# A change to a kernel

A Trainium2 kernel in Tile. Each change is traced through the code before it is run; then its result is given, and at the end why.

## The inputs

From the reference program:

~~~python
D_MODEL = 1024
BATCH = 1
SEQ = 256
DEPTH = 2
GRID_W = 64
CTX_LEN = 256
EPS = 1e-6
HEAD_DIM = 64
N_Q_HEADS = 8
N_KV_HEADS = 2
Q_PER_KV = N_Q_HEADS // N_KV_HEADS
ATTN_WIDTH = N_Q_HEADS * HEAD_DIM
KV_WIDTH = N_KV_HEADS * HEAD_DIM
WINDOW = 128
ATTN_BLOCK = 128
ROPE_THETA = 10000.0
AXIS_DIM = HEAD_DIM // 2
HG_HEADS = 4
HG_K = 64
HG_V = 64
HG_WIDTH = HG_HEADS * HG_V
HG_CHUNK = 64
GM_GROUPS = 4
GM_DIM = 64
GM_WIDTH = GM_GROUPS * GM_DIM
GM_CHUNK = 128
MIX_WIDTH = ATTN_WIDTH + HG_WIDTH + GM_WIDTH
IN_SPLITS = (ATTN_WIDTH, KV_WIDTH, KV_WIDTH, HG_WIDTH, HG_WIDTH, HG_WIDTH, HG_WIDTH, HG_WIDTH, GM_WIDTH, GM_WIDTH)
IN_WIDTH = ATTN_WIDTH + 2 * KV_WIDTH + 5 * HG_WIDTH + 2 * GM_WIDTH
FFN_DIM = 2816
N_EXPERTS = 8
TOP_K = 2
EXPERT_DIM = 3584
N_DENSE = (DEPTH + 1) // 2
N_MOE = DEPTH // 2
kernel_name = 'hybrid_hgrn2_swa_gmlp_moe_dit_block'
_drawn_inputs = setup_inputs
def setup_inputs(seed: int = 0) -> dict:
    key = jax.random.key(seed)
    ks = jax.random.split(key, 24)
    D = D_MODEL
    def nrm(k, shape, s):
        return jax.random.normal(k, shape, jnp.float32) * s
    return {
        'x': nrm(ks[0], (BATCH, SEQ, D), 1.0),
        'c': nrm(ks[1], (BATCH, D), 1.0),
        'ctx': nrm(ks[2], (BATCH, CTX_LEN, D), 1.0),
        'c_ctx': nrm(ks[3], (D,), 1.0),
        'w_ada': nrm(ks[4], (DEPTH, D, 6 * D), 0.5 * D ** -0.5),
        'b_ada': nrm(ks[5], (DEPTH, 6 * D), 0.02),
        'w_in': nrm(ks[6], (DEPTH, D, IN_WIDTH), D ** -0.5),
        'w_out': nrm(ks[7], (DEPTH, MIX_WIDTH, D), MIX_WIDTH ** -0.5),
        'q_norm_gain': 1.0 + nrm(ks[8], (DEPTH, HEAD_DIM), 0.02),
        'k_norm_gain': 1.0 + nrm(ks[9], (DEPTH, HEAD_DIM), 0.02),
        'attn_sink': nrm(ks[10], (DEPTH, N_Q_HEADS), 0.5),
        'hgrn_lower_bound': nrm(ks[11], (2, DEPTH, HG_WIDTH), 1.0),
        'hgrn_out_gain': 1.0 + nrm(ks[12], (DEPTH, HG_V), 0.02),
        'gmlp_w_s': nrm(ks[13], (DEPTH, GM_GROUPS, GM_CHUNK, GM_CHUNK), GM_CHUNK ** -0.5),
        'gmlp_b_s': 1.0 + nrm(ks[14], (DEPTH, GM_GROUPS, GM_CHUNK), 0.02),
        'gmlp_norm_gain': 1.0 + nrm(ks[15], (DEPTH, GM_WIDTH), 0.02),
        'ffn_w_gate': nrm(ks[16], (N_DENSE, D, FFN_DIM), D ** -0.5),
        'ffn_w_up': nrm(ks[17], (N_DENSE, D, FFN_DIM), D ** -0.5),
        'ffn_w_down': nrm(ks[18], (N_DENSE, FFN_DIM, D), FFN_DIM ** -0.5),
        'moe_router': nrm(ks[19], (N_MOE, D, N_EXPERTS), D ** -0.5),
        'moe_w_gate': nrm(ks[20], (N_MOE, N_EXPERTS, D, EXPERT_DIM), D ** -0.5),
        'moe_w_up': nrm(ks[21], (N_MOE, N_EXPERTS, D, EXPERT_DIM), D ** -0.5),
        'moe_w_down': nrm(ks[22], (N_MOE, N_EXPERTS, EXPERT_DIM, D), EXPERT_DIM ** -0.5),
    }
def setup_inputs(seed=0):
    import zlib
    import numpy as np
    out = dict(_drawn_inputs(seed))
    spreads = {}
    factors = {'q_norm_gain': 8.0,
     'k_norm_gain': 8.0,
     'attn_sink': 8.0,
     'hgrn_lower_bound': 3.62,
     'hgrn_out_gain': 8.0,
     'gmlp_b_s': 8.0,
     'gmlp_norm_gain': 8.0}
    for name, (base, spread) in spreads.items():
        noise = np.random.default_rng([zlib.crc32(name.encode()), seed]).standard_normal(out[name].shape)
        drawn = base * np.exp(spread * noise) if base else spread * noise
        out[name] = jnp.asarray(drawn.astype(out[name].dtype))
    for name, factor in factors.items():
        out[name] = (out[name] * factor).astype(out[name].dtype)
    return out
~~~

## The kernel

This version passes the check below. Parts that the changes do not touch are left out, as marked.

~~~python
from collections import deque
import numpy as np
from contextlib import ExitStack
import concourse.bass as bass
import concourse.tile as tile
from concourse import mybir
F32 = mybir.dt.float32
F32R = mybir.dt.float32r
U8 = mybir.dt.uint8
U32 = mybir.dt.uint32
I32 = mybir.dt.int32
AF = mybir.ActivationFunctionType
# ... lines 13 to 16 left out
P = 128
D = 1024
KD = 8
# ... lines 20 to 27 left out
LAT = (0, 1)
CTX = (2, 3)
TTS = (2, 3, 0, 1)
class Mem:
    def __init__(self):
        self.free = {4: deque(), 2: deque(), 1: deque()}
        self.used = {}
    def add(self, pool, kb, n, mark=""):
        self.free[kb].extend(pool.ring(1024 * kb, name=f"m{mark}{kb}_{i}") for i in range(n))
    def get(self, kb, shape, name, dt=F32):
        slot = self.free[kb].popleft()
        n = int(np.prod(shape[1:]))
        t = slot.tile([P, 256 * kb], dt, name=name)[:, :n]
        if len(shape) > 2:
            d = "abcd"[:len(shape) - 1]
            t = t.rearrange(f"p ({' '.join(d)}) -> p {' '.join(d)}", **{x: int(m) for x, m in zip(d, shape[1:])})
        self.used[id(t)] = kb, slot, t
        return t
    def room(self, kb, n):
        for _ in range(1 << 16):
            if len(self.free[kb]) >= n:
                return
            yield
        raise RuntimeError("no slot is ever freed")
    def put(self, *tiles):
        for t in tiles:
            kb, slot, _ = self.used.pop(id(t))
            self.free[kb].append(slot)
class Stream:
    def __init__(self, nc, plan, mem, raw, hl):
        self.nc, self.plan, self.mem = nc, plan, mem
# ... lines 59 to 64 left out
    def grow(self, raw, hl):
        free = self.mem.free[4]
        self.raw_free.extend(free.popleft() for _ in range(raw))
        self.hl_free.extend((free.popleft(), free.popleft()) for _ in range(hl))
    def close(self):
        for _, _, s in self.hl.values():
# ... lines 71 to 74 left out
    def load(self):
        while self.n_dma < len(self.plan) and self.raw_free:
            i = self.n_dma
            ap, w = self.plan[i]
            slot = self.raw_free.popleft()
            r = slot.tile([P, 1024], F32, name=f"raw{i}")
            self.raw[i] = r, slot
            self.nc.sync.dma_start(r[:, :w], ap)
            self.n_dma += 1
    def step(self):
# ... lines 85 to 89 left out
            self.hl[i] = [x.tile([P, 1024], F32R, name=f"{t}{i}") for x, t in zip(s, ("hi", "lo"))] + [s]
        h, l, _ = self.hl[i]
# ... lines 92 to 100 left out
        if self.part == 2 or whole:
# ... lines 102 to 104 left out
            self.raw_free.append(slot)
            self.load()
    def tick(self, n=1):
        for _ in range(n):
            if self.n_split < self.n_dma and (self.part or self.hl_free):
                self.step()
    def need(self, n=1):
        while self.n_done < self.n_out:
            self.hl_free.append(self.hl.pop(self.n_done)[2])
            self.n_done += 1
        while self.n_split < self.n_out + n:
            self.step()
        r = [self.hl[i][:2] for i in range(self.n_out, self.n_out + n)]
        self.n_out += n
        return r[0] if n == 1 else r
class Gen:
# ... lines 121 to 127 stand in the diff
        while gens:
            for g in list(gens):
                try:
                    next(g)
                except StopIteration:
                    gens.remove(g)
    @staticmethod
    def chain(*gens):
        for g in gens:
            yield from g
    @staticmethod
    def weave(*gens, n=8):
        gens = deque(gens)
        live = []
        while gens or live:
            while gens and len(live) < n:
                live.append(gens.popleft())
            for g in list(live):
                if next(g, Gen) is Gen:
# ... lines 147 to 152 stand in the diff
            yield
    def mm3(self, ps, lh, ll, rh, rl, start, stop):
        mm = self.nc.tensor.matmul
        i = mm(ps, lh, rh, start=start, stop=False, skip_group_check=True)
        mm(ps, ll, rh, start=False, stop=False, skip_group_check=True)
        mm(ps, lh, rl, start=False, stop=stop, skip_group_check=True)
        return i
    def small_rstd(self, ssq, inv, tag):
        nc, pl = self.nc, self.sm
        sh = list(ssq.shape)
        a, y, s, o = (pl.tile(sh, F32, tag=t, name=t, bufs=4) for t in ("rsa", "rsy", "rss", tag))
        nc.vector.tensor_scalar(a, ssq, inv, EPS, op0=ALU.mult, op1=ALU.add)
        self.act(y, a, AF.Ln)
        self.act(y, y, AF.Exp, scale=-0.5)
        nc.vector.tensor_tensor(s, y, y, op=ALU.mult)
        nc.vector.scalar_tensor_tensor(s, s, -0.5, a, op0=ALU.mult, op1=ALU.mult)
        nc.vector.scalar_tensor_tensor(o, s, 1.5, y, op0=ALU.add, op1=ALU.mult)
# ... lines 170 to 187 stand in the diff
        def ld(name, shape, src=None):
            t = cp.tile(shape, F32, name=name)
            nc.gpsimd.dma_start(t, A[name] if src is None else src)
            return t
        def bc(name, shape):
            ap = A[name]
            n = int(np.prod(shape[1:]))
            return ld(name, shape, bass.AP(tensor=ap.tensor, offset=ap.offset, ap=[[0, P], [1, n]]))
        self.bcol = ld("bcol", [P, 2, 48])
# ... lines 197 to 214 left out
        self.mods = [cp.tile([P, 48, 2], F32, name=f"mods{l}") for l in range(2)]
# ... lines 216 to 228 left out
        nc, mem = self.nc, self.mem
# ... lines 230 to 258 left out
    def ada_chunk(self, l, n, w=None):
        nc, mem = self.nc, self.mem
# ... lines 261 to 264 left out
        ps = self.psum("u")
# ... lines 266 to 274 left out
        yield from self.mem.room(2, 1)
        sb = mem.get(2, [P, 512], "adas")
        self.act(sb, ps, AF.Copy)
        self.done(ps)
        yield
        yield from self.avail("t")
# ... lines 281 to 285 left out
        m = self.mods[l][:, 4 * n:4 * n + 4, :]
        b = self.bcol[:, l, 4 * n:4 * n + 4]
        nc.vector.reduce_sum(m, p2.rearrange("p (c j r) -> p c r j", c=4, j=4)[:, :, 0:2, :], axis=AX.X)
        self.done(p2)
        nc.vector.tensor_tensor(m, m, b[:, :, None].to_broadcast([P, 4, 2]), op=ALU.add)
# ... lines 291 to 296 stand in the diff
        self.act(s, self.X[k], AF.Square)
        if k == 0:
            self.sq = s
        else:
            nc.vector.tensor_tensor(self.sq, self.sq, s, op=ALU.add)
            mem.put(s)
    def norm_mod(self, l, base):
        nc, mem = self.nc, self.mem
        X, mods, acc = self.X, self.mods[l], self.sq
        ps = self.psum("u")
        nc.tensor.matmul(ps, self.ones, acc, start=True, stop=True)
        a, y = mem.get(2, [P, T], "na"), mem.get(2, [P, T], "ny")
        nc.vector.tensor_scalar(a, ps, 1.0 / D, EPS, op0=ALU.mult, op1=ALU.add)
        self.done(ps)
        self.act(y, a, AF.Ln)
        self.act(y, y, AF.Exp, scale=-0.5)
        self.act(acc, y, AF.Square)
        nc.vector.scalar_tensor_tensor(a, a, -0.5, acc, op0=ALU.mult, op1=ALU.mult)
        nc.vector.scalar_tensor_tensor(y, a, 1.5, y, op0=ALU.add, op1=ALU.mult)
# ... lines 316 to 318 left out
        for k in range(KD):
            h = mem.get(4, [P, 2, T], f"hx{k}", F32R)
            self.hx.append(h)
            t = mem.get(2, [P, T], "nt")
            sl = [slice(256 * z, 256 * z + 256) for z in range(2)]
            sc = [mods[:, base + 8 + k, z:z + 1] for z in range(2)]
            sh = [mods[:, base + k, z:z + 1] for z in range(2)]
            if k % 2 == 0:
                for z, s in enumerate(sl):
                    nc.vector.scalar_tensor_tensor(t[:, s], X[k][:, s], sc[z], y[:, s], op0=ALU.mult, op1=ALU.mult)
                    self.act(h[:, 0, s], t[:, s], AF.Identity, bias=sh[z])
                for z, s in enumerate(sl):
                    nc.vector.scalar_tensor_tensor(h[:, 1, s], t[:, s], sh[z], h[:, 0, s].bitcast(F32),
                                                   op0=ALU.add, op1=ALU.subtract)
            else:
                nc.gpsimd.tensor_tensor(t, X[k], y, op=ALU.mult)
                for z, s in enumerate(sl):
                    self.act(t[:, s], t[:, s], AF.Identity, scale=sc[z], bias=sh[z])
                self.act(h[:, 0], t, AF.Copy)
                nc.vector.tensor_tensor(h[:, 1], t, h[:, 0].bitcast(F32), op=ALU.subtract)
# ... lines 339 to 345 stand in the diff
            tts = TTS if l == 0 or name in self.ALL1 else LAT
            ps, bank, first = {}, {}, None
            for tt in tts[::2]:
# ... lines 349 to 351 left out
            for kh in range(2):
                wh, wl = self.ws.need()
                wh, wl = (x.rearrange("p (k n) -> p k n", k=4) for x in (wh, wl))
                for tt in tts:
                    ts = slice(tt * P, tt * P + P)
                    for k in range(4):
# ... lines 358 to 360 left out
                                     kh == 1 and k == 3)
                        if new:
                            if tt % 2:
# ... lines 364 to 369 stand in the diff
                    self.ws.tick()
                    yield name
    def opened(self, name, l):
        st, mem = self.st, self.mem
        nq = 4 if l == 0 else 2
        if name == "gu":
            st["uv"] = [mem.get(4, [P, 2, 512], "uv") for _ in range(nq // 2)]
        elif name == "hff":
            st["k2"] = [mem.get(4, [P, 2, 512], "hk") for _ in range(2)]
# ... lines 379 to 382 left out
        elif name == "hi":
            st["v4"] = mem.get(4, [P, 4, 256], "hv")
        elif name == "hq":
            st["q4"] = mem.get(4, [P, 4, 256], "hq")
        elif name == "hg":
            st["gg"] = mem.get(4, [P, 4, 256], "hgg")
        elif name == "akv":
            st["kv"] = mem.get(4, [P, 4, 256], "akv")
        elif name == "aq0":
            st["aq"] = [mem.get(4, [P, 2, 512], "aq") for _ in range(nq // 2)]
    def uv(self, tt, h):
        return self.st["uv"][tt // 2][:, tt % 2, 256 * h:256 * h + 256]
    def aq(self, tt):
        return self.st["aq"][tt // 2][:, tt % 2]
    def silu(self, ps, o, c):
        nc = self.nc
        e = self.mem.get(1, [P, 256], "ge")
        self.act(e, ps, AF.Exp, scale=-1.0)
        nc.vector.tensor_scalar(e, e, BIG, None, op0=ALU.min)
        self.act(e, e, AF.Ln, bias=self.one)
        self.act(e, e, AF.Exp, scale=-1.0)
# ... lines 404 to 414 stand in the diff
        s = slice(256 * d, 256 * d + 256)
        e, g = mem.get(1, [P, 256], "ge"), mem.get(1, [P, 256], "gg")
        k = st["k", tt][:, s]
        self.act(e, ps, AF.Exp, scale=-1.0)
        nc.vector.tensor_scalar(e, e, BIG, None, op0=ALU.min)
        self.act(g, e, AF.Ln, bias=self.one)
        self.act(k, g, AF.Exp, scale=-1.0)
        nc.vector.tensor_tensor(k, k, e, op=ALU.mult)
        if l == 1:
            nc.vector.tensor_tensor(k, k, self.nlb[:, d], op=ALU.mult)
            nc.vector.tensor_tensor(e, e, self.lb1[:, d], op=ALU.mult)
            self.act(e, e, AF.Ln, bias=self.one)
            nc.vector.tensor_tensor(g, g, e, op=ALU.subtract)
        self.act(st["gh", tt][:, s], g, AF.Copy)
        nc.vector.tensor_tensor(st["gl", tt][:, s], g, st["gh", tt][:, s].bitcast(F32), op=ALU.subtract)
        mem.put(e, g)
    def evac_hi(self, l, tt, ps, name):
        v = self.st["v", tt] = self.st["v4"][:, tt]
        self.act(v, ps, AF.Copy)
# ... lines 434 to 436 left out
    def evac_hg(self, l, tt, ps, name):
        g = self.st["g", tt] = self.st["gg"][:, tt]
        self.silu(ps, g, 1.0)
        gv = g.rearrange("p (h d) -> p h d", h=4)
# ... lines 441 to 447 left out
        nc, st, mem = self.nc, self.st, self.mem
        gh, gl, k, v = (st[x, tt] for x in ("gh", "gl", "k", "v"))
        yield from self.avail("u")
        ps = self.psum("u")
# ... lines 452 to 458 left out
        self.act(kd, ps, AF.Exp, scale=-1.0)
# ... lines 460 to 477 left out
    def hgrn_step(self, d, tt, el):
        nc, st = self.nc, self.st
        kv = st["KV", tt][:, 2 * d:2 * d + 2]
        S = self.mem.get(1, [P, 2, P], f"S{d}")
        nc.gpsimd.memset(S, 0.0)
        prev = st.get(("S", d))
# ... lines 484 to 493 left out
    def hgrn_ctx_states(self):
        nc, st = self.nc, self.st
        E = {}
        for tt in CTX:
# ... lines 498 to 504 left out
            e = self.sm.tile([P, 4, 2], F32, tag="elc", name="elc", bufs=2)
            self.act(e, ps[:, :8].rearrange("p (a b) -> p a b", b=2), AF.Exp, scale=-1.0)
            self.done(ps)
# ... lines 508 to 515 left out
        for tt in CTX:
            self.mem.put(st["KV", tt])
    def hgrn_transposes(self, tt):
        nc, st = self.nc, self.st
        for kind in ("kf", "kb", "q"):
            yield from self.avail("t")
            ps = self.psum("t")
            src = st["q", tt] if kind == "q" else st["k", tt]
# ... lines 524 to 529 stand in the diff
            yield
    def hgrn_expo(self, tt, lv):
        nc, st = self.nc, self.st
        E = []
        for d in range(2):
            yield from self.avail("u")
# ... lines 536 to 542 left out
            yield from self.mem.room(2, 1)
            e = self.mem.get(2, [P, 2, 2, P], f"E{d}")
            self.act(e.rearrange("p l h t -> p h l t"), ps.rearrange("p (h l t) -> p h l t", h=2, l=2),
                     AF.Exp, scale=-1.0)
            self.done(ps)
            E.append(e)
        return E
    def hgrn_cum(self, tt, E):
        nc, st = self.nc, self.st
# ... lines 552 to 557 left out
    def hgrn_scores(self, tt):
        nc, st, mem = self.nc, self.st, self.mem
        yield from self.mem.room(2, 1)
        ST = st["ST", tt] = mem.get(2, [P, 2, 2, P], "ST")
        yield from self.mem.room(1, 1)
        ks = mem.get(1, [P, 256], "ks")
        dg = self.sm.tile([P, 4], F32, tag="dg", name="dg", bufs=2)
        nc.vector.tensor_tensor(ks, st["k", tt][:, :256], st["k", tt][:, 256:], op=ALU.add)
# ... lines 566 to 575 left out
        yield
        for n, lv in enumerate(order):
            if n < 3:
# ... lines 579 to 584 stand in the diff
                def v(x):
                    return x.rearrange("p (b c m) -> p b c m", c=2, m=m)
                e = [v(E[lv][d][:, j].rearrange("p h t -> p (h t)")) for d in range(2)]
                yield from self.mem.room(1, 2)
# ... lines 589 to 595 left out
                yield from self.avail("u", 2)
                pp = [self.psum("u") for _ in range(2)]
# ... lines 598 to 615 left out
    def hgrn_out(self, l, tt, Sin):
        nc, st, mem = self.nc, self.st, self.mem
# ... lines 618 to 635 left out
        ss = self.sm.tile([P, 4], F32, tag="hss", name="hss", bufs=2)
# ... lines 637 to 639 left out
        nc.vector.reduce_sum(ss, sq, axis=AX.X)
        rs = self.small_rstd(ss, 1.0 / 64, "hrs")
# ... lines 642 to 654 left out
    def hgrn(self, l):
        st, mem = self.st, self.mem
        st["Ss"] = []
        def states(tts, last):
            Sin = {}
            for d in range(2):
                for j, tt in enumerate(tts if d == 0 else tts[::-1]):
                    Sin[d, tt] = st.get(("S", d))
                    if j == 0 or not last:
                        self.hgrn_step(d, tt, st["el", d, tt])
            return Sin
        def outs(tts, Sin):
            return self.weave(*[self.hgrn_out(l, tt, [Sin[0, tt], Sin[1, tt]]) for tt in tts])
        if l == 0:
            yield from self.weave(self.hgrn_tile(2), self.hgrn_tile(3))
            mem.put(st["k2"][1])
            Sin = states(CTX, False)
            yield
            yield from self.weave(self.hgrn_tile(0), self.hgrn_tile(1), outs(CTX, Sin))
        else:
            yield from self.weave(self.hgrn_ctx_states(), self.hgrn_tile(0), self.hgrn_tile(1))
        mem.put(st["k2"][0])
        Sin = states(LAT, True)
        yield
        yield from outs(LAT, Sin)
        mem.put(st["v4"], st["q4"], st["gg"], *st["Ss"])
# ... lines 681 to 689 left out
    def attn_tables(self, l):
# ... lines 691 to 694 left out
        for ti in range(2):
            for z, g in enumerate((self.qgs, self.kg[:, l])):
# ... lines 697 to 699 left out
                gv = g.rearrange("p (a b c) -> p a b c", a=2, b=2)
                for b in range(2):
                    nc.vector.tensor_tensor(o[:, :, b], r[:, :, b], gv[:, :, 1 - b], op=ALU.mult)
    def attn_keys(self, l):
        nc, st, mem = self.nc, self.st, self.mem
        KT = st["KT"] = [mem.get(4, [P, 2, T], "KT", F32R) for _ in range(2)]
        ss = self.sm.tile([P, 4, 2], F32, tag="kss", name="kss")
        for tt in TTS:
            k = st["kv"][:, tt, :128].rearrange("p (h d) -> p h d", h=2)
            kk = mem.get(1, [P, 2, 64], "kk")
            nc.vector.tensor_tensor(kk, k, k, op=ALU.mult)
            nc.vector.reduce_sum(ss[:, tt, :], kk, axis=AX.X)
            mem.put(kk)
        rs = self.small_rstd(ss, 1.0 / 64, "krs")
        yield
        for tt in TTS:
            k = st["kv"][:, tt, :128].rearrange("p (h d) -> p h d", h=2)
            yield from self.mem.room(1, 1)
            kt = mem.get(1, [P, 2, 2, 64], "kk")
            kk, k2 = kt[:, 0], kt[:, 1]
            if tt in LAT:
                nc.vector.tensor_tensor(kk, k, self.rt[:, tt, 2][:, None, :].to_broadcast([P, 2, 64]), op=ALU.mult)
                self.swap_mul(k2, k, self.rt[:, tt, 3], 2)
                nc.vector.tensor_tensor(kk, kk, k2, op=ALU.add)
            else:
                nc.vector.tensor_tensor(kk, k, self.kg[:, l][:, None, :].to_broadcast([P, 2, 64]), op=ALU.mult)
            nc.vector.tensor_tensor(kk, kk, rs[:, tt, :, None].to_broadcast([P, 2, 64]), op=ALU.mult)
            yield from self.mem.room(2, 1)
            kd = mem.get(2, [P, 2, 2, 2, 64], "kdup", F32R)
            self.act(kd[:, 0], kk[:, :, None, :].to_broadcast([P, 2, 2, 64]), AF.Copy)
            nc.vector.tensor_tensor(kd[:, 1, :, 0], kk, kd[:, 0, :, 0].bitcast(F32), op=ALU.subtract)
            nc.vector.tensor_copy(kd[:, 1, :, 1], kd[:, 1, :, 0].bitcast(F32))
            yield
            yield from self.avail("t")
            ps = self.psum("t")
            for j in range(4):
                nc.tensor.transpose(ps[:, j * P:j * P + P],
                                    kd[:, j // 2, j % 2].rearrange("p a b -> p (a b)").bitcast(F32), self.ident)
            for z in range(2):
                self.act(KT[z][:, :, tt * P:tt * P + P], ps[:, 256 * z:256 * z + 256].rearrange("p (a b) -> p a b", a=2),
                         AF.Copy)
# ... lines 741 to 765 stand in the diff
            nc.vector.tensor_tensor(t1, q, self.rt[:, tt, 0][:, None, :].to_broadcast([P, 4, 64]), op=ALU.mult)
            self.swap_mul(t2, q, self.rt[:, tt, 1], 4)
            nc.vector.tensor_tensor(t1, t1, t2, op=ALU.add)
        else:
            nc.vector.tensor_tensor(t1, q, self.qgs[:, None, :].to_broadcast([P, 4, 64]), op=ALU.mult)
        nc.vector.tensor_tensor(t1, t1, rs, op=ALU.mult)
        yield from mem.room(4, 3)
        qt = mem.get(4, [P, 2, 512], "qt", F32R)
        qd, QT = qt[:, 0].rearrange("p (h z d) -> p h z d", h=4, z=2), qt[:, 1].rearrange("p (h t) -> p h t", h=4)
        self.act(qd[:, :, 0], t1, AF.Copy)
# ... lines 776 to 778 left out
        yield from self.avail("t")
        ps = self.psum("t")
        for j in range(4):
            nc.tensor.transpose(ps[:, j * P:j * P + P], qd[:, j].rearrange("p a b -> p (a b)").bitcast(F32), self.ident)
        self.act(QT, ps.rearrange("p (a b) -> p a b", a=4), AF.Copy)
        self.done(ps)
# ... lines 785 to 789 left out
        sm, nm, es = (self.sm.tile([P, 4], F32, tag=n, name=n, bufs=4) for n in ("asum", "anm", "aes"))
# ... lines 791 to 824 left out
        nc.vector.tensor_tensor(es, nm, self.sink[:, l, 4 * g:4 * g + 4], op=ALU.add)
        self.act(es, es, AF.Exp)
        nc.vector.tensor_tensor(es, es, sm, op=ALU.add)
        nc.vector.reciprocal(es, es)
        yield from self.mem.room(1, 1)
        o = mem.get(1, [P, 4, 64], "ao")
        nc.vector.tensor_tensor(o, po[:, :256].rearrange("p (h d) -> p h d", h=4),
                                es[:, :, None].to_broadcast([P, 4, 64]), op=ALU.mult)
        self.done(po)
        yield
        yield from self.avail("t")
# ... lines 836 to 841 left out
        yield
    def gmlp(self, l, tts):
        nc, st, mem = self.nc, self.st, self.mem
# ... lines 845 to 856 stand in the diff
            mem.put(sq)
            yield
        rs = self.small_rstd(ss[:, t0:t0 + n], 1.0 / 64, "grs")
        yield
        for tt in tts:
            g4 = self.uv(tt, 1).rearrange("p (g c) -> p g c", g=4)
            nc.vector.tensor_tensor(g4, g4, rs[:, tt - t0, :, None].to_broadcast([P, 4, 64]), op=ALU.mult)
            nc.vector.tensor_tensor(self.uv(tt, 1), self.uv(tt, 1), gm, op=ALU.mult)
            yield
            yield from self.avail("u")
            ps = self.psum("u")
            for g in range(4):
                cs = slice(64 * g, 64 * g + 64)
                nc.tensor.matmul(ps[:, cs], wt[:, g], self.uv(tt, 1)[:, cs], start=True, stop=True, skip_group_check=True)
            nc.vector.tensor_tensor(g4, ps[:, :256].rearrange("p (g c) -> p g c", g=4),
                                    self.bsT[:, l, :, None].to_broadcast([P, 4, 64]), op=ALU.add)
            self.done(ps)
            nc.vector.tensor_tensor(self.uv(tt, 0), self.uv(tt, 0), self.uv(tt, 1), op=ALU.mult)
            yield
            yield from self.avail("t")
            pt = self.psum("t")
            for j in range(2):
                nc.tensor.transpose(pt[:, j * P:j * P + P], self.uv(tt, 0)[:, j * P:j * P + P], self.ident)
            self.to_mix(6, tt, pt)
            yield
        mem.put(wt, gm, *st["uv"])
    def mixer(self, l, filler):
        mem = self.mem
        self.st = {}
        tts = TTS if l == 0 else LAT
        if l == 0:
            self.mix = self.mixt = [mem.get(4, [P, 2, T], "mix") for _ in range(4)]
        else:
            self.mixt = [mem.get(4, [P, 4, 256], "mix") for _ in range(2)]
# ... lines 891 to 928 stand in the diff
        for k in ks:
            if l == 0:
                t = mem.get(4, [P, 2, T], f"mx{k}", F32R)
                self.mxt.append(t)
            elif k % 2 == 0:
                t2 = mem.get(4, [P, 2, 2, 256], f"mx{k}", F32R)
                self.mxt.append(t2)
            m = self.mx[k] = t if l == 0 else t2[:, k % 2]
            s = self.mix[k // 2][:, k % 2]
            self.act(m[:, 0], s, AF.Copy)
            nc.vector.tensor_tensor(m[:, 1], s, m[:, 0].bitcast(F32), op=ALU.subtract)
    def out_proj0(self):
        for d in range(8):
# ... lines 942 to 944 left out
            for j, k in enumerate(self.KORD):
# ... lines 946 to 950 left out
    def residual(self, col, d, ps, square=True):
# ... lines 952 to 959 left out
    def ffn(self):
        nc, mem, hx = self.nc, self.mem, self.hx
# ... lines 962 to 1042 left out
        nc, mem = self.nc, self.mem
        ps = self.psum("u")
# ... lines 1045 to 1054 left out
    def router_scaled(self):
        nc = self.nc
        self.rsc = self.sm.tile([P, KD, 8], F32, tag="rsc", name="rsc", bufs=1)
        nc.vector.tensor_tensor(self.rsc, self.router, self.mods[1][:, 32:40, 0:1].to_broadcast([P, KD, 8]), op=ALU.mult)
        ps = self.psum("t")
        for k in range(KD):
            self.mm(ps, ps[:, :8], self.mods[1][:, 24 + k, 0:1].to_broadcast([P, P]), self.router[:, k], k == 0, k == 7)
        self.shr = self.sm.tile([P, 8], F32, tag="shr", name="shr", bufs=1)
        nc.vector.tensor_copy(self.shr, ps[:, :8])
        self.done(ps)
    def moe_prep(self, ga, sh, sc):
        nc, sm, mem, xt = self.nc, self.sm, self.mem, self.xt
# ... lines 1067 to 1069 left out
        ss, lg = t_("mss", [P, 2]), t_("lg", [P, 2, 8])
# ... lines 1071 to 1075 left out
        rs = []
# ... lines 1077 to 1081 left out
        for tt in LAT:
# ... lines 1083 to 1118 left out
        chain = nc.vector.tensor_copy(rk, pr[:, :24].rearrange("p (a b) -> p a b", a=3))
# ... lines 1120 to 1130 left out
        for tt in LAT:
# ... lines 1132 to 1141 left out
        nc, mem = self.nc, self.mem
        oh = mem.get(4, [P, 2, ne, P], "oh", F32R)
        for tt in LAT:
# ... lines 1145 to 1183 left out
        nc, mem = self.nc, self.mem
        (xh, xl), ohT, gs, done = xg
        py = [self.psum("mm") for i in range(2)]
# ... lines 1187 to 1234 left out
        for tt in LAT:
# ... lines 1236 to 1250 left out
    def moe_rest_expert(self, one):
        nc, A, mem = self.nc, self.A, self.mem
        cols = [self.sm.tile([P, 2, 8], F32, tag=f"col{i}", name=f"col{i}", bufs=1) for i in range(3)]
# ... lines 1254 to 1284 left out
    def plan(self):
        A = self.A
# ... lines 1287 to 1310 left out
    def done(self, *banks):
        for b in banks:
            self.banks[self.kind[id(b)]].append(b)
    def avail(self, kind, n=1):
        for _ in range(1 << 16):
            if len(self.banks[kind]) >= n:
                return
            yield
        raise RuntimeError("no bank is ever freed")
    def mm(self, bank, out, lhsT, rhs, start, stop):
        i = self.nc.tensor.matmul(out, lhsT, rhs, start=start, stop=stop, skip_group_check=True)
        if start and id(bank) in self.last:
            self.after(i, self.last[id(bank)])
        self.last[id(bank)] = i
    def ada(self, chunks):
        for l, n in chunks:
            yield from self.ada_chunk(l, n)
    def build(self):
        nc, tc, A = self.nc, self.tc, self.A
        with ExitStack() as ctx:
            cp = ctx.enter_context(tc.tile_pool(name="const", bufs=1))
            self.sm = ctx.enter_context(tc.tile_pool(name="small", bufs=2))
# ... lines 1333 to 1337 left out
            ps = ctx.enter_context(tc.tile_pool(name="ps", bufs=1, space=PSUM))
# ... lines 1339 to 1344 left out
            self.sil = cp.tile([P, KD, 32], F32, name="sil")
# ... lines 1346 to 1349 left out
            self.ws.load()
            w += [self.ada_load(0, n) for n in (1, 3)]
            nc.gpsimd.memset(self.sil, 0.0)
            self.act(self.sil[:, :, 0:2], cT, AF.Silu)
            self.load_consts(cp)
            self.lnexp()
# ... lines 1356 to 1359 left out
            for i, n in enumerate((0, 2, 1, 3)):
                self.run(self.ada_chunk(0, n, w[i]))
                if i == 1:
                    for _ in range(4):
                        next(nm)
            self.run(nm)
            mem.put(*self.Xt)
            self.load_masks()
            def filler0():
# ... lines 1369 to 1377 stand in the diff
            if self.dbg: self.dbg_mix("mix0")
            if self.stop == "mix0": return c1.close()
# ... lines 1380 to 1402 stand in the diff
                yield
                yield from self.out_early(rows["ga"])
# ... lines 1405 to 1409 left out
            mem.free[2].clear()
            mem.free[1].clear()
            c1.close()
            more = ctx.enter_context(tc.tile_pool(name="more", bufs=1, side="right"))
            mem.add(more, 4, N4B, "x")
            self.ws.grow(RAW2 - RAW1, SP2 - SP1)
            self.ws.load()
# ... lines 1417 to 1428 left out
    def moe_layer(self):
        nc, tc, mem = self.nc, self.tc, self.mem
# ... lines 1431 to 1434 left out
        for e in range(0, NE, 2):
            bg = self.moe_gather(e + 2, 2, 0, xg, *srg) if e + 2 < NE else iter(())
            for i, _ in enumerate(self.chain(self.moe_expert(xg[e], self.ws.need),
# ... lines 1438 to 1441 left out
            for _ in bg:
                pass
# ... lines 1444 to 1449 left out
        for tt in LAT:
            for z in range(2):
                s = slice(512 * z, 512 * z + 512)
                self.nc.sync.dma_start(self.out[tt * P:tt * P + P, s], self.xt[tt][:, s])
# ... lines 1454 to 1461 stand in the diff
    Mf = np.zeros((P, 8, P), np.float32)
    Mb = np.zeros((P, 8, P), np.float32)
    mask = np.zeros((P, 7, P), np.float32)
    for lv in range(7):
# ... lines 1466 to 1468 left out
        Mf[:, lv] = np.where(right, (r >= mid) & (r <= j), (r > j) & (r < mid))
        Mb[:, lv] = np.where(right, (r >= mid) & (r < j), (r >= j) & (r < mid))
# ... lines 1471 to 1473 left out
    rev = np.stack([r > j, r < j], 1).astype(np.float32)
    band = np.zeros((P, 2, P), np.float32)
    band[:, 0] = np.where(j <= r, 0.0, NEG)
    band[:, 1] = np.where(j >= r, 0.0, NEG)
    pos = np.arange(256)
    inv = (10000.0 ** (-np.arange(0, 32, 2, dtype=np.float32) / 32)).astype(np.float32)
    ar = (pos // 64).astype(np.float32)[:, None] * inv
    ac = (pos % 64).astype(np.float32)[:, None] * inv
    cos = np.concatenate([np.cos(ar), np.cos(ar), np.cos(ac), np.cos(ac)], 1)
    sin = np.concatenate([-np.sin(ar), np.sin(ar), -np.sin(ac), np.sin(ac)], 1)
    rope = np.stack([cos, sin], 1).reshape(2, P, 2, 64).transpose(1, 0, 2, 3)
    f = lambda a: np.ascontiguousarray(a, dtype=np.float32)
    return dict(Mf=f(Mf), Mb=f(Mb), lmask=f(mask), rev=f(rev), band=f(band),
                rope=f(rope), ident=np.eye(P, dtype=np.float32),
                iota=f(np.broadcast_to(np.arange(256), (P, 256))),
                tri=f(r < j))
def _layout(inp):
    g = {k: np.asarray(v) for k, v in inp.items()}
    c = np.ascontiguousarray
    d = _consts()
    xc = np.concatenate([g["x"][0], g["ctx"][0]], 0)
    d["xT"] = c(xc.T.reshape(KD, P, T).transpose(1, 0, 2))
# ... lines 1496 to 1505 stand in the diff
    d["w_out0"] = c(w[0].reshape(KD, P, KD, P).transpose(2, 1, 0, 3))
    d["w_out1"] = c(w[1].reshape(KD, P, 2, 512)[list(Gen.KORD)].reshape(4, 2, P, 2, 512).transpose(3, 0, 2, 1, 4))
    gu = np.stack([g["ffn_w_gate"][0], g["ffn_w_up"][0]], 0)
    d["ffn_gu"] = c(gu.reshape(2, KD, P, 22, P).transpose(3, 0, 2, 1, 4))
    d["ffn_d"] = c(g["ffn_w_down"][0].reshape(2, 11, P, 8, P).transpose(0, 3, 2, 1, 4))
    for n, s in (("moe_g", "moe_w_gate"), ("moe_u", "moe_w_up")):
        d[n] = c(g[s][0].reshape(NE, 4, 2, P, 7, 512).transpose(0, 4, 1, 3, 2, 5))
    d["moe_d"] = c(g["moe_w_down"][0].reshape(NE, 28, P, D))
    d["router"] = c(g["moe_router"][0].reshape(KD, P, NE).transpose(1, 0, 2))
# ... lines 1515 to 1519 left out
def kernel(**inputs):
# ... lines 1521 to 1524 left out
    A = {}
    for n, a in arrays.items():
        A[n] = nc.dram_tensor("in_" + n, a.shape, mybir.dt.from_np(a.dtype), kind="ExternalInput").ap()
# ... lines 1528 to 1532 left out
~~~

## The check

Each version is built for the chip and then run in the instruction-level simulator with its race detector on. The run must end, and the outputs must be finite and agree with the reference within bounds. A version can fail by a data race, a semaphore race, a deadlock, NaN or inf, wrong values, a read of memory that it has not written, or a refusal by the build. The simulator fills memory that was never written with NaN and refuses most reads of bytes that still belong to an earlier tile. Tile gives a tile its slot at its first write; tiles of one tag take their slots in the order in which the code first writes them, while other ready work may be reordered; a deadlock over slots is found when the kernel is built.

## Change 1, to the kernel above

~~~diff
--- before.py
+++ after.py
@@ -121,7 +121,7 @@
     def __init__(self, tc, A, out):
         self.tc, self.nc, self.A, self.out = tc, tc.nc, A, out
         self.dbg = self.stop = self.table = None
-        self.gelus = []
+        self.others, self.exps = [], []
     @staticmethod
     def run(*gens):
         gens = [g for g in gens if g is not None]
@@ -147,6 +147,11 @@
                     live.remove(g)
                 else:
                     yield
+    @staticmethod
+    def slowly(g, n):
+        for _ in g:
+            for _ in range(n + 1):
+                yield
     def ticking(self, g, n=1):
         for _ in g:
             self.ws.tick(n)
@@ -170,18 +175,21 @@
         return o
     def act(self, out, in_, func, **kw):
         i = self.nc.scalar.activation(out, in_, func, **kw)
-        if func in (AF.Exp, AF.Ln) and self.table is not None:
+        if func in (AF.Exp, AF.Ln):
             self.after(i, self.table)
-        elif func == AF.Gelu:
-            self.gelus.append(i)
+            self.exps.append(i)
+        elif func in (AF.Gelu, AF.Silu):
+            for e in self.exps:
+                self.after(i, e)
+            self.others.append(i)
         return i
     def after(self, a, b):
         self.tc.add_manual_dep(a.ins, b.ins.name, NOSYNC, reason="order")
     def lnexp(self):
         t = self.nc.scalar.preload_act_table_set(LNEXP)
-        for g in self.gelus:
+        for g in self.others:
             self.after(t, g)
-        self.gelus = []
+        self.others, self.exps = [], []
         self.table = t
     def load_consts(self, cp):
         nc, A = self.nc, self.A
@@ -291,6 +299,42 @@
         if 2 <= n < 4 or 8 <= n < 10:
             nc.vector.tensor_scalar(m, m, 1.0, None, op0=ALU.add)
         yield
+    def ada_columns(self):
+        nc, mem, A = self.nc, self.mem, self.A
+        sil = []
+        for z in range(2):
+            yield from mem.room(4, 3)
+            t = mem.get(4, [P, D], "silb")
+            nc.gpsimd.dma_start(t, bass.AP(tensor=A["crow"].tensor, offset=A["crow"].offset + D * z, ap=[[0, P], [1, D]]))
+            self.act(t, t, AF.Silu)
+            sil.append(t)
+        yield from mem.room(4, 2)
+        junk = mem.get(4, [P, D], "junk")
+        todo = [(0, i) for i in range(40, 48)] + [(1, i) for i in range(48)]
+        w = {}
+        def load(i):
+            w[i] = mem.get(4, [P, D], "adat")
+            nc.sync.dma_start(w[i], A["w_adaT"][todo[i][0], todo[i][1]])
+        for i, (l, c) in enumerate(todo):
+            if i not in w:
+                yield from mem.room(4, 1)
+                load(i)
+            if i + 1 < len(todo) and mem.free[4]:
+                load(i + 1)
+            yield
+            zs = 2 if l == 0 or c < 16 else 1
+            for z in range(zs):
+                nc.vector.scalar_tensor_tensor(junk, w[i], 1.0, sil[z], op0=ALU.mult, op1=ALU.mult,
+                                               accum_out=self.mods[l][:, c, z:z + 1])
+            mem.put(w.pop(i))
+            if c % 8 == 7:
+                m = self.mods[l][:, c - 7:c + 1, :zs]
+                b = self.bcol[:, l, c - 7:c + 1]
+                nc.vector.tensor_tensor(m, m, b[:, :, None].to_broadcast([P, 8, zs]), op=ALU.add)
+                if c in (15, 39):
+                    nc.vector.tensor_scalar(m, m, 1.0, None, op0=ALU.add)
+            yield
+        mem.put(junk, *sil)
     def square(self, k):
         nc, mem = self.nc, self.mem
         s = mem.get(2, [P, T], "nsq")
@@ -339,7 +383,7 @@
             mem.put(t)
             yield
         mem.put(y)
-    COLS = ("gu", "gv", "hff", "hfb", "hq", "hi", "hg", "akv", "aq0", "aq1")
+    COLS = ("hff", "hfb", "hq", "hi", "hg", "akv", "aq0", "aq1", "gu", "gv")
     ALL1 = ("hff", "hfb", "hi", "akv")
     def proj(self, l):
         for name in self.COLS:
@@ -364,6 +408,8 @@
                                 self.after(i, first)
                             first = i
                     if kh == 1:
+                        while len(self.mem.free[1]) < 2:
+                            yield name
                         getattr(self, "evac_" + name[:2])(l, tt, ps[tt], name)
                         if tt in bank:
                             self.done(bank[tt])
@@ -404,11 +450,9 @@
         nc.vector.scalar_tensor_tensor(o, ps, c, e, op0=ALU.mult, op1=ALU.mult)
         self.mem.put(e)
     def evac_gu(self, l, tt, ps, name):
-        self.act(self.uv(tt, 0), ps, AF.Gelu)
+        self.act(self.uv(tt, 0), ps, AF.Copy)
     def evac_gv(self, l, tt, ps, name):
-        self.act(self.uv(tt, 1), ps, AF.Gelu)
-        if tt == 1:
-            self.lnexp()
+        self.act(self.uv(tt, 1), ps, AF.Copy)
     def evac_hf(self, l, tt, ps, name):
         nc, st, mem = self.nc, self.st, self.mem
         d = name == "hfb"
@@ -524,6 +568,7 @@
             o = 256 if kind == "kb" else 0
             for hp in range(2):
                 nc.tensor.transpose(ps[:, hp * P:hp * P + P], src[:, o + hp * P:o + hp * P + P], self.ident)
+            yield from self.mem.room(1, 1)
             t = st[kind + "T", tt] = self.mem.get(1, [P, 256], "T" + kind)
             self.act(t, ps[:, :256], AF.Copy)
             self.done(ps)
@@ -579,6 +624,7 @@
                 E[order[n + 1]] = yield from self.hgrn_expo(tt, order[n + 1])
                 yield
             if lv == 6:
+                yield from mem.room(1, 2)
                 self.hgrn_cum(tt, E[6])
             for j in range(2 if lv < 6 else 1):
                 m = 64 >> (lv + j)
@@ -741,25 +787,25 @@
             self.done(ps)
             mem.put(kt, kd)
             yield
-    def attn_qstats(self, tts):
+    def attn_qstats(self, tts, g):
         nc, st = self.nc, self.st
-        ss = self.sm.tile([P, 4, 8], F32, tag="qss", name="qss")
+        ss = self.sm.tile([P, 4, 4], F32, tag="qss", name="qss")
         for tt in tts:
-            yield from self.mem.room(2, 1)
-            t = self.mem.get(2, [P, 8, 64], "aqs")
-            self.act(t, self.aq(tt).rearrange("p (h d) -> p h d", h=8), AF.Square)
+            yield from self.mem.room(1, 1)
+            t = self.mem.get(1, [P, 4, 64], "aqs")
+            self.act(t, self.aq(tt)[:, 256 * g:256 * g + 256].rearrange("p (h d) -> p h d", h=4), AF.Square)
             nc.vector.reduce_sum(ss[:, tt], t, axis=AX.X)
             self.mem.put(t)
             yield
         t0, n = min(tts), len(tts)
-        rs = self.small_rstd(ss[:, t0:t0 + n], 1.0 / 64, "qrs")
+        rs = self.small_rstd(ss[:, t0:t0 + n], 1.0 / 64, f"qrs{g}")
         for i in range(n):
-            st["qrs", t0 + i] = rs[:, i]
+            st["qrs", t0 + i, g] = rs[:, i]
         yield
     def attn_tile(self, l, tt, g):
         nc, st, mem = self.nc, self.st, self.mem
         q = self.aq(tt)[:, 256 * g:256 * g + 256].rearrange("p (h d) -> p h d", h=4)
-        rs = st["qrs", tt][:, 4 * g:4 * g + 4, None].to_broadcast([P, 4, 64])
+        rs = st["qrs", tt, g][:, :, None].to_broadcast([P, 4, 64])
         yield from self.mem.room(1, 2)
         t1, t2 = mem.get(1, [P, 4, 64], "aq1"), mem.get(1, [P, 4, 64], "aq2")
         if tt in LAT:
@@ -845,12 +891,17 @@
         yield from self.mem.room(2, 1)
         wt = mem.get(2, [P, 4, P], "wsT")
         nc.gpsimd.dma_start(wt, self.A["wsT"][l])
+        yield from mem.room(1, 1)
         gm = mem.get(1, [P, 256], "gmg")
         ap = self.A["gmlp_norm_gain"]
         nc.gpsimd.dma_start(gm, bass.AP(tensor=ap.tensor, offset=ap.offset + 256 * l, ap=[[0, P], [1, 256]]))
         t0, n = min(tts), len(tts)
+        for uv in st["uv"]:
+            self.act(uv, uv, AF.Gelu)
+        self.lnexp()
         ss = self.sm.tile([P, 4, 4], F32, tag="gss", name="gss")
         for tt in tts:
+            yield from mem.room(1, 1)
             sq = mem.get(1, [P, 256], "gsq")
             self.act(sq, self.uv(tt, 1), AF.Square)
             nc.vector.reduce_sum(ss[:, tt], sq.rearrange("p (g c) -> p g c", g=4), axis=AX.X)
@@ -891,38 +942,34 @@
             self.mix = [self.mixt[i // 2][:, 2 * (i % 2):2 * (i % 2) + 2] for i in range(4)]
         self.mx, self.mxt = {}, []
         self.attn_tables(l)
-        gm, hg = self.gmlp(l, tts), self.hgrn(l)
+        gm, hg = self.flagged("gm", self.gmlp(l, tts)), self.flagged("hg", self.hgrn(l))
+        at0 = self.chain(self.attn_keys(l), self.attn_qstats(tts, 0),
+                         self.weave(*[self.attn_tile(l, tt, 0) for tt in tts], n=3))
+        at1 = self.chain(self.attn_qstats(tts, 1), self.weave(*[self.attn_tile(l, tt, 1) for tt in tts], n=3))
         sides = []
         prev = None
-        def advance(n):
-            for s, r in list(sides):
-                for _ in range(n * r):
+        starts = dict(hi=(hg, 2), aq0=(at0, 1))
+        def advance():
+            for s, n in list(sides):
+                for _ in range(n):
                     if next(s, self) is self:
-                        sides.remove((s, r))
+                        sides.remove((s, n))
                         break
         for name in self.proj(l):
             if name != prev:
-                if prev == "gv":
-                    sides.append((gm, 1))
+                if prev in starts:
+                    sides.append(starts[prev])
                 if prev == "hfb" and l == 1:
                     mem.put(self.lbt)
-                if prev == "hq":
-                    for _ in gm:
-                        pass
-                    sides = []
-                if prev == "hi":
-                    sides.append((hg, 2))
                 prev = name
-            advance(1)
+            advance()
         mem.put(*self.hx)
-        at = self.chain(self.attn_keys(l), self.attn_qstats(tts),
-                        self.weave(*[self.attn_tile(l, tt, g) for g in range(2) for tt in tts], n=3))
-        self.st["late"] = self.chain(*[s for s, _ in sides])
-        self.run(self.flagged(self.st["late"]), at, filler)
+        rest = [s for s, _ in sides if s is not at0]
+        self.run(*rest, gm, self.chain(at0, at1), filler)
         mem.put(self.st["kv"], *self.st["aq"], *self.st["KT"], self.rt)
-    def flagged(self, g):
+    def flagged(self, name, g):
         yield from g
-        self.st["done"] = True
+        self.st["done", name] = True
     KORD = (6, 7, 4, 5, 0, 1, 2, 3)
     def split_mix(self, l, ks):
         nc, mem = self.nc, self.mem
@@ -1369,9 +1416,8 @@
                 yield from self.ada([(0, n) for n in range(4, 8)])
                 yield from mem.room(4, 10)
                 self.load_X()
-                yield from self.ada([(0, n) for n in range(8, 12)])
+                yield from self.ada([(0, n) for n in range(8, 10)])
                 self.lower_bound()
-                yield from self.ada([(1, n) for n in range(0, 4)])
             self.mixer(0, self.ticking(filler0()))
             self.split_mix(0, self.KORD)
             mem.put(*self.mixt)
@@ -1380,23 +1426,21 @@
             self.run(self.out_proj0())
             if self.dbg: self.dbg_x("x1")
             self.run(self.norm_mod(0, 24))
-            self.run(self.ffn())
+            self.run(self.ffn(), self.slowly(self.ada_columns(), 1))
             if self.dbg: self.dbg_x("x2")
             if self.stop == "ffn0": return c1.close()
             self.lnexp()
             self.run(self.norm_mod(1, 0))
             self.tokens()
+            self.router_scaled()
             rows = {}
             def filler1():
-                yield from self.ada([(1, n) for n in range(4, 12)])
                 for c, n in ((16, "ga"), (24, "sh"), (32, "sc"), (40, "gf")):
                     yield from mem.room(4, 4)
                     yield from self.avail("t", 2)
                     rows[n] = self.rows_of(c, n)
                     yield
-                yield from self.avail("t")
-                self.router_scaled()
-                while "done" not in self.st:
+                while ("done", "hg") not in self.st or ("done", "gm") not in self.st:
                     yield
                 yield from mem.room(4, 8)
                 self.split_mix(1, self.KORD[:4])
@@ -1454,8 +1498,8 @@
 RAW1, SP1 = 3, 2
 RAW2, SP2 = 16, 5
 PRE = 2
-N4, N2, N1 = 31, 12, 34
-N4B = 14
+N4, N2, N1 = 34, 12, 22
+N4B = 11
 def _consts():
     t = np.arange(P)
     r, j = t[:, None], t[None, :]
@@ -1496,10 +1540,12 @@
     cc = np.stack([g["c"][0], g["c_ctx"]], 1)
     d["cT"] = c(cc.reshape(KD, P, 2).transpose(1, 0, 2))
     d["w_ada"] = c(g["w_ada"].reshape(2, 4, 2, P, 12, 512).transpose(0, 4, 1, 3, 2, 5))
+    d["w_adaT"] = c(g["w_ada"].reshape(2, D, 48, P).transpose(0, 2, 3, 1))
+    d["crow"] = c(np.stack([g["c"][0], g["c_ctx"]], 0))
     d["bcol"] = c(g["b_ada"].reshape(2, 48, P).transpose(2, 0, 1))
     o = dict(aq=(0, 512), ak=(512, 640), av=(640, 768), hq=(768, 1024), hff=(1024, 1280), hfb=(1280, 1536),
              hi=(1536, 1792), hg=(1792, 2048), gu=(2048, 2304), gv=(2304, 2560))
-    cols = np.concatenate([np.arange(*o[n]) for n in ("gu", "gv", "hff", "hfb", "hq", "hi", "hg", "ak", "av", "aq")])
+    cols = np.concatenate([np.arange(*o[n]) for n in ("hff", "hfb", "hq", "hi", "hg", "ak", "av", "aq", "gu", "gv")])
     w = g["w_in"][:, :, cols]
     d["w_in"] = c(w.reshape(2, 2, 4, P, 10, 256).transpose(0, 4, 1, 3, 2, 5))
     w = g["w_out"]
~~~

### Trace

1. The hunks in order.
   - `__init__`: `gelus` becomes `others, exps`.
   - `slowly`: passes n+1 yields for each step of a generator.
   - `act`/`lnexp`: order-only edges among Exp/Ln, the preload, and Gelu/Silu.
   - `ada_columns`: new. It takes 4 KiB slots "silb"×2, "junk" and "adat", reads DRAM `crow` and `w_adaT`, and writes `mods`.
   - `COLS` is reordered, and `proj` gains a wait for two 1 KiB slots.
   - `evac_gu/gv`: Copy instead of Gelu.
   - `room(1, …)` calls are added in `hgrn_transposes`, `hgrn_scores` and `gmlp`.
   - `attn_qstats` works per g, with tags `qss` and `qrs0/1`.
   - `gmlp` applies Gelu to the whole `uv` and then calls `lnexp`.
   - `mixer` gets a new schedule and flags named "gm" and "hg".
   - `filler0` and `filler1` lose ada chunks, and `router_scaled` moves earlier.
   - N4 goes 31→34, N1 34→22, N4B 14→11. `_layout` adds two arrays and reorders `cols`.

2. Can `self.after(i, self.table)` meet `table = None` now that the guard is gone? In `build` the first activation is `self.act(self.sil[:, :, 0:2], cT, AF.Silu)`, then `load_consts`, then `self.lnexp()`. The visible Exp/Ln users (`norm_mod`, evacuations, attention) come later. The first Silu finds `exps` empty. The printed order supplies the table before the first Exp.

3. Can the new edges close a cycle? `for e in self.exps: self.after(i, e)` points to instructions already issued. `lnexp` points the preload at earlier Gelus and Silus, and later Exps point at that preload. Every edge runs backward in written order, as slot reuse does. Could an Exp run under a Silu table in `ffn`? The Trainium skill's page on activation LUTs says a compiler pass puts a load before every activation that needs one. The values do not depend on these edges.

4. `ada_columns`, layout. `w_adaT` is `reshape(2, D, 48, P).transpose(0, 2, 3, 1)`, so `[l, c]` is [128, 1024] with entry [p, d] = w_ada[l, d, 128c+p]. `sil[z]` is row z of `crow` on every partition through step 0; z=0 is c and z=1 is c_ctx, as in `cT`. The sum along the free axis is column c of the modulation, with shape [P, 1] in `mods[l][:, c, z:z+1]`. All SBUF operands start at partition 0, 4 KiB each. `junk` is overwritten each time, in order on the vector engine under Tile's tracking.

5. Bias and the +1. For c=47, l=0: columns 40..47 receive `bcol[:, 0, 40:48]`. For l=1, c=15 adds 1 to columns 8..15, and c=39 to 32..39. The old code added 1 for n=2,3 (columns 8..15) and n=8,9 (32..39). These agree, and layer 0 column 39 is still done by `filler0` with `range(8, 10)`.

6. For l=1, c≥16 only z=0 is written. Who reads z=1? `norm_mod(1, 0)` reads columns 0..15 at both z, and those are written. `router_scaled` uses `0:1`. `rows_of` lies in left-out lines, so no fault is shown there.

7. Are `mods[0]` columns 40..47 written before `ffn` reads them? They come first in `todo`. Each column costs two generator yields, doubled by `slowly(…, 1)`: 8 × 2 × 2 = 32 rounds, plus any wait in `room(4, 3)`. All 56 columns take about 224 rounds. The yields and first residual of `ffn` are left out. The plan layout puts 11 gate/up blocks ahead of the first down half, so the window looks sufficient, but the deciding lines are hidden.

8. Slots in `ada_columns`: three resident plus one or two "adat". Trip i=0: `i not in w`, `room(4, 1)`, load 0, then load 1 only if a slot is free. In a middle trip the prefetch is already in `w`. In the last, i=55, no prefetch is made. `mem.put(w.pop(i))` comes after the reads. The prefetch could take a slot that `ffn` wants; the `ffn` gets are hidden.

9. `COLS` against `_layout`: hff, hfb, hq, hi, hg, then ak+av (256 columns, "akv"), aq (512: "aq0", "aq1"), gu, gv. Ten blocks of 256 match one for one. The plan lines are not altered by the diff.

10. Readiness of the sides. `hg` starts when the name leaves "hi", as before: k, gh, gl, q and v exist. Its gate is read only in `hgrn_out`, after the tile stage. `at0` starts when "aq0" ends; "akv" is complete, and `attn_tile(l, tt, 0)` reads the first 256 columns, which "aq0" fills. `at1` waits for the end of `proj`. `gm` starts after `proj`, so `uv` is whole before `self.act(uv, uv, AF.Gelu)`; at l=1 one tile holds tt 0 and 1.

11. Slots without a guard: `KT` takes two 4 KiB slots, `kk` one of 1 KiB, `opened("gu")` two of 4 KiB. From 34, `RAW1 + 2*SP1` = 7 leaves 27. Known holders at gu: hx 8, mix 4, k2 at most 2, v4, q4, gg, kv 4, aq 2, KT 2, uv 2 = 24, plus `qt` and the hidden gh/gl tiles. `mem.put(st["k2"][1])` may come earlier. This is tight. An empty queue would raise while building, but the printed lines do not show emptiness.

12. Can the new wait `while len(self.mem.free[1]) < 2: yield name` stall? Each yield runs `advance()`, so the holders move on. At hff no side has begun and 22 are free. The total held by waiting sides involves left-out gets, so it cannot be formed.

13. `attn_qstats`: at l=0, t0=0, n=4, keys (0..3, g), each rs [P, 4], broadcast by `[:, :, None]` to [P, 4, 64]. At l=1, n=2. Two tags keep g=0 and g=1 apart.

14. Flags: `filler1` waits for both names in the current `st`. If `hg` finishes within `proj`, its flag is already set and `rest` is empty. `chain(at0, at1)` with an exhausted `at0` moves on. `router_scaled` takes a "t" bank with no other generator running.

15. Space: +3×4 KiB −12×1 KiB = 0 in the first phase. In the second, N4 +3 and N4B −3 cancel. The old single `qrs` tag of 128 bytes becomes two of 64.

16. Weighing: no certain fault appears. The riskiest access is the `ffn` read of `mods[0]` columns 40..47, closed only by their place at the head of `todo` and the 32-round estimate. Next is the unguarded 4 KiB gets at "gu", which would be a build refusal. The forecast is a pass, with moderate doubt over hidden slot counts.

Verdict before the run: it passes the check (chance of passing: 69 in 100).

### Result

The version passed the check.

## Why change 1 passed

A near version read memory that it had not written, or went out of bounds:

~~~text
RuntimeError: Attempt to read data for sbuf tensor mix_6658 (id: 952) accessed memory that's potentially conflicting with
  - adat_6525 (line 40, 
~~~

From that version to this one:

~~~diff
--- before.py
+++ after.py
@@ -943,5 +943,5 @@
         self.mx, self.mxt = {}, []
         self.attn_tables(l)
-        gm, hg = self.gmlp(l, tts), self.hgrn(l)
+        gm, hg = self.flagged("gm", self.gmlp(l, tts)), self.flagged("hg", self.hgrn(l))
         at0 = self.chain(self.attn_keys(l), self.attn_qstats(tts, 0),
                          self.weave(*[self.attn_tile(l, tt, 0) for tt in tts], n=3))
@@ -965,14 +965,10 @@
             advance()
         mem.put(*self.hx)
-        rest = [s for s, _ in sides]
-        if rest[0] is hg:
-            rest[0] = self.flagged(hg)
-        else:
-            self.st["done"] = True
-        self.run(*rest[:-1], self.chain(gm), self.chain(rest[-1], at1), filler)
+        rest = [s for s, _ in sides if s is not at0]
+        self.run(*rest, gm, self.chain(at0, at1), filler)
         mem.put(self.st["kv"], *self.st["aq"], *self.st["KT"], self.rt)
-    def flagged(self, g):
+    def flagged(self, name, g):
         yield from g
-        self.st["done"] = True
+        self.st["done", name] = True
     KORD = (6, 7, 4, 5, 0, 1, 2, 3)
     def split_mix(self, l, ks):
@@ -1445,5 +1441,5 @@
                     rows[n] = self.rows_of(c, n)
                     yield
-                while "done" not in self.st:
+                while ("done", "hg") not in self.st or ("done", "gm") not in self.st:
                     yield
                 yield from mem.room(4, 8)
~~~

The likeliest break was `filler1` at layer 1. After its wait it runs `self.split_mix(1, self.KORD[:4])`, that is k = 6, 7, 4, 5. It reads `self.mix[3]` (filled by `gmlp` through `self.to_mix(6, tt, pt)`) and `self.mix[2]`, both views of the second `mixt` tile.

Before the change, `for _ in gm: pass` drained `gmlp` during the projection, so one flag covering the remaining sides was enough. Change 1 runs `gm` after the projection, beside the filler. The line that keeps it right is `while ("done", "hg") not in self.st or ("done", "gm") not in self.st`, with both generators wrapped by `flagged`.

The near version set "done" when `hg` ended, or at once in its `else`, and ran `self.chain(gm)` unflagged. `split_mix` could then be written before `gmlp`'s writes. Its message reports a read of a `mix` tile whose bytes belong to `adat`, the weight tile of `ada_columns`, which uses the same 4 KiB slots. The reader is likely the Copy in `split_mix`; the part of the message that is printed, which is cut short, names no instruction.

The rule comes from the check's text and the message: bytes not yet written by the new tile still belong to the earlier one. Tile orders only accesses in the order written, so the generator order has to put the write first.

The trace in hindsight. Step 14 decided it: `filler1` waits for both names. It did not follow the wait to the `split_mix` read of what `gmlp` writes, and step 16 ranked other risks higher. Two details are too broad. Step 4's "4 KiB each" does not hold for the `accum_out` operand, which is one [P, 1] column. Step 8's "In a middle trip the prefetch is already in `w`" holds only when `mem.free[4]` had a slot on the trip before; otherwise the trip waits in `room(4, 1)` and loads its own tile. Steps 6, 7, 8, 11 and 12 rested in part on left-out lines, as they said; step 10's gate "read only in `hgrn_out`" also rests on left-out lines. Step 7's reading of `ffn` order was an estimate. The pass settles, for this build and simulator run, the doubts about columns 40..47, the 4 KiB gets at "gu", and the wait for two 1 KiB slots. A chip run: not run.

To carry over. When a change moves a producer from a drained position to one interleaved with its consumer, check that the consumer's wait names that producer's own completion, and list which generator writes each part of a shared tile.
